# A change to a kernel

A Trainium2 kernel in raw Bass. Each change is traced through the code before it is run; then its result is given, and at the end why.

## The inputs

From the reference program:

~~~python
D_MODEL = 1024
BATCH = 1
SEQ = 256
DEPTH = 2
MIX_WIDTH = D_MODEL
M_HEADS = 4
M_HEAD_DIM = (MIX_WIDTH // 2) // M_HEADS
M_WIDTH = M_HEADS * M_HEAD_DIM
A_HEADS = 8
A_HEAD_DIM = (MIX_WIDTH - M_WIDTH) // A_HEADS
A_WIDTH = A_HEADS * A_HEAD_DIM
D_FF = 4 * D_MODEL
CONV_WIDTH = 5
M_CHUNK = 64
DILATED_PATTERNS = ((128, 1), (512, 4), (2048, 16))
BAND_BLOCK = 64
ROPE_THETA = 10000.0
NORM_EPS = 1e-6
NEG_INF = -1e30
IN_SPLITS = (M_WIDTH, M_WIDTH, M_WIDTH, M_WIDTH, 2 * M_HEADS, 2 * M_HEADS, A_WIDTH, A_WIDTH, A_WIDTH)
IN_WIDTH = 4 * M_WIDTH + 4 * M_HEADS + 3 * A_WIDTH
N_MIXERS = 2
POOL_WINDOWS = (2, 4, 8, 16)
POOL_GROUPS = len(POOL_WINDOWS)
POOL_GROUP_DIM = D_MODEL // POOL_GROUPS
N_HEADS = 16
N_KV_GROUPS = 4
HEADS_PER_GROUP = N_HEADS // N_KV_GROUPS
HEAD_DIM = D_MODEL // N_HEADS
Q_DIM = N_HEADS * HEAD_DIM
KV_DIM = N_KV_GROUPS * HEAD_DIM
N_BRANCHES = 3
IN_PROJ_DIM = Q_DIM + 2 * N_BRANCHES * KV_DIM + N_BRANCHES * N_HEADS
CMP_STRIDE = 16
def setup_inputs(seed=0):
    out = dict(first_inputs(seed))
    for name, value in second_inputs(seed + 1).items():
        if name != "x":
            out[name + "_2"] = value
    return out
def setup_inputs(seed=0):
    import zlib
    import numpy as np
    out = dict(_drawn_inputs(seed))
    spreads = {}
    factors = {'gate_i_b': 8.0,
     'head_norm_g': 3.848,
     'nsa_pe_k_2': 8.0,
     'nsa_w1_k_2': 3.085,
     'nsa_w2_k_2': 3.171,
     'nsa_pe_v_2': 3.909}
    for name, (base, spread) in spreads.items():
        noise = np.random.default_rng([zlib.crc32(name.encode()), seed]).standard_normal(out[name].shape)
        drawn = base * np.exp(spread * noise) if base else spread * noise
        out[name] = __import__('jax').numpy.asarray(drawn.astype(out[name].dtype))
    for name, factor in factors.items():
        out[name] = (out[name] * factor).astype(out[name].dtype)
    return out
~~~

## The kernel

This version passes the check below. Parts that the changes do not touch are left out, as marked.

~~~python
import math
from contextlib import ExitStack
import numpy as np
import concourse.bass as bass
from concourse import mybir
F32 = mybir.dt.float32
F32R = mybir.dt.float32r
I32 = mybir.dt.int32
ALU = mybir.AluOpType
ACT = mybir.ActivationFunctionType
AX = mybir.AxisListType
P = 128
S = 256
D = 1024
# ... lines 15 to 20 left out
N_EXP = 8
FE = 3584
# ... lines 23 to 74 left out
class Mark:
    def __init__(self, sem, value):
        self.sem, self.value = sem, value
# ... lines 78 to 83 left out
class Queues:
# ... lines 85 to 89 left out
        self.last = {}
        self.dcount = {}
        self.ends = []
# ... lines 93 to 95 left out
        self.last = {}
# ... lines 97 to 100 left out
    def add(self, eng, fn, waits, chain, own=None):
# ... lines 102 to 120 left out
    def v(self, fn, *w):
        return self.add("vector", fn, w, True)
    def a(self, fn, *w):
        return self.add("scalar", fn, w, True)
    def dma(self, eng, sem, out, in_, *w):
        n = self.dcount[sem] = self.dcount.get(sem, 0) + 16
        self.add(eng, lambda e: e.dma_start(out, in_).then_inc(sem, 16), w, False)
        return Mark(sem, n)
    def number(self):
        count = {}
        after = {}
        for part in self.parts:
# ... lines 133 to 135 left out
            ends = {}
            for eng in ("tensor", "vector", "scalar"):
                n = base.get(eng, 0)
                ops = [o for o in self.q.get((part, eng), []) if not o.own]
# ... lines 140 to 161 left out
    def emit(self, e, eng, part, seen):
        for op in self.q.get((part, eng), []):
# ... lines 164 to 173 left out
            if ins is not None and (op.used or op.own):
                ins.then_inc(op.sem, 1 + op.extra)
class Banks:
    def __init__(self, psum, numbers):
        self.psum, self.numbers, self.n = psum, numbers, 0
        self.free = {}
    def take(self):
        b = self.numbers[self.n % len(self.numbers)]
# ... lines 182 to 188 stand in the diff
        def sem(name):
            return ctx.enter_context(nc.semaphore(name))
        def sb(name, cols, dt=F32, rows=P):
            return ctx.enter_context(nc.sbuf_tensor(name, [rows, cols], dt))
        q = Queues(nc, {e: sem(f"s_{e}") for e in ("tensor", "vector", "scalar")})
        psum = ctx.enter_context(nc.psum_tensor("psum", [P, 8, 512], F32))
# ... lines 195 to 200 left out
        X = sb("X", 2 * D)[:].rearrange("p (t n) -> p t n", t=2)
# ... lines 202 to 206 left out
        EPS = sb("EPS", 2)
        TMP2 = sb("TMP2", 512)
        AR = sb("AR", 16416)
# ... lines 210 to 213 left out
        s_x, s_c, s_p, s_out = sem("s_x"), sem("s_c"), sem("s_p"), sem("s_out")
        s_hi, s_lo, s_use = sem("s_hi"), sem("s_lo"), sem("s_use")
        def C(name, rows=P):
            a, n = at[name]
            return cons[0:rows, a:a + n]
        def C2(name):
            return C(name).rearrange("p (t n) -> p t n", t=2)
# ... lines 221 to 226 left out
            small[0] = a + n
            return SML[:, a:a + n]
        units = []
# ... lines 230 to 235 stand in the diff
                return k * n
            def hi(e):
                if u >= len(units):
# ... lines 239 to 241 left out
                return e.activation(HI[:, h:h + n], ring[:, r:r + n], ACT.Copy)
# ... lines 243 to 256 left out
        def unit(src, k, n, defer=False):
# ... lines 258 to 270 left out
            return view(HI), view(LO), Mark(s_lo, u + 1), (s_use, u + 1)
        def group3(out_ap, trios, start, stop):
# ... lines 273 to 277 left out
                                       stop=stop and n == m - 1)
                        n += 1
                return ins
            return go
        def of(ready, t):
            return ready[t] if isinstance(ready, dict) else ready
        def gemm_cols(w, a, b, nt, ready, swap=0, major=False, mid=None):
            n = b - a
            kk = 4 if n > 256 else 8
            banks = [B4.take() for _ in range(nt)]
            us = []
            def part(k0, t):
                hv, lv, mk, own = us[k0 // kk]
                _, bank, fr = banks[t]
                ts = slice((t ^ swap) * P, (t ^ swap) * P + P)
                return q.pe(group3(bank[:, 0:n], [
                    (XTH[:, k0 + k, ts], XTL[:, k0 + k, ts], hv[:, k, :], lv[:, k, :])
                    for k in range(kk)], k0 == 0, k0 + kk == KB),
                    of(ready, t), mk, fr if k0 == 0 else None, own=own if t == nt - 1 else None)
            def get(k0):
                us.append(unit(w[k0 * P:(k0 + kk) * P, a:b].rearrange("(k p) n -> p k n", p=P),
                               kk, n, major and k0 + kk == KB))
            ops = {}
            if major:
                for k0 in range(0, KB, kk):
                    get(k0)
# ... lines 304 to 309 stand in the diff
                    for t in range(nt):
                        ops[t] = part(k0, t)
                    for f in (mid or {}).get(k0 // kk, ()):
                        f()
            return [(bk[0], bk[1][:, 0:n], ops[t]) for t, bk in enumerate(banks)]
        def gemm_rows(w, a, kb, hb, nt, acc, start, stop, ready, major=False):
            us, ops = [], {}
            def part(k0, t):
                hv, lv, mk, own = us[k0 // 2]
                ts = slice(t * P, t * P + P)
                for nh in range(2):
                    bk = acc[t * 2 + nh]
                    ns = slice(nh * 512, nh * 512 + 512)
# ... lines 323 to 345 left out
        def bcast(src, n):
            i = bc_n[0] % 2
            bc_n[0] += 1
            dst = bcs[:, i * D:i * D + n]
            mark = q.dma("gpsimd", s_bc[i], dst, src.partition_broadcast(P), bc_free[i])
            return i, dst, mark
        def bdone(i, op):
            bc_free[i] = op
# ... lines 354 to 374 left out
        B4 = Banks(psum, [0, 1, 2, 3])
        BA = [4, 5, 6, 7]
        acc_free = [None] * 8
        def mms(b, out_ap, pairs, *waits, start=True, stop=True):
            def go(e):
                for n, (l, r) in enumerate(pairs):
                    ins = e.matmul(out_ap, lhsT=l, rhs=r, start=start and n == 0,
                                   stop=stop and n == len(pairs) - 1)
                return ins
            return q.pe(go, *waits)
        def bc3(ap, n, axis=2):
            a = ap.unsqueeze(axis)
            sh = list(a.shape)
# ... lines 388 to 394 stand in the diff
                    def go(e, bank=bank, tt=tt, k0=k0):
                        for j in range(4):
                            ins = e.transpose(bank[:, j * P:(j + 1) * P], src(tt, k0 + j), ident)
# ... lines 398 to 404 stand in the diff
            op = None
            for k0 in range(0, KB, 4):
                b, bank, fr = B4.take()
                def go(e, bank=bank, k0=k0):
                    for j in range(4):
                        ins = e.transpose(bank[:, j * P:(j + 1) * P], src(k0 + j), ident)
                    return ins
                t = q.pe(go, ready, fr, m_id)
                pv = bank.rearrange("p (k s) -> p k s", k=4)
                xh = XTH[:, k0:k0 + 4, tt * P:(tt + 1) * P]
                xl = XTL[:, k0:k0 + 4, tt * P:(tt + 1) * P]
                h = q.a(lambda e, xh=xh, pv=pv: e.activation(xh, pv, ACT.Copy), t)
                op = q.v(lambda e, xh=xh, xl=xl, pv=pv: e.tensor_tensor(
# ... lines 418 to 424 stand in the diff
            if kind == "ln":
                bi, bv, mb = bcast(b, D)
            stat, ops = {}, {}
            dst = ROWS if kind == "rms" and cols else X
            def gather(t):
                st = sm(12) if kind == "ln" else sm(2)
                for nh in range(2):
                    o = source(t, nh)
                    xs = X[:, t, nh * 512:nh * 512 + 512]
                    if kind == "ln":
                        o = q.v(lambda e, xs=xs, nh=nh: e.bn_stats(st[:, nh * 6:nh * 6 + 6], xs), o)
# ... lines 436 to 439 left out
            def apply(t):
                st, o = stat[t]
# ... lines 442 to 450 left out
                else:
                    o = q.v(lambda e: e.tensor_tensor(mv[:, 0:1], st[:, 0:1], st[:, 1:2], ALU.add), o)
                    o = q.a(lambda e: e.activation(r, mv[:, 0:1], ACT.Sqrt, scale=1.0 / D,
                                                   bias=EPS[:, 1:2]), o)
                    q.v(lambda e: e.reciprocal(r, r), o)
                    ops[t] = q.v(lambda e: e.scalar_tensor_tensor(
                        dst[:, t, :], x, r, gv, ALU.mult, ALU.mult), mg)
            def turn(t):
                if cols:
                    done[t] = split_tile(lambda k: dst[:, t, k * P:(k + 1) * P], t, ops[t])
            done = {}
            gather(0)
            apply(0)
            flush()
# ... lines 465 to 471 stand in the diff
            return (done if cols else ops), ops[1]
        def rope(src, dst, nh, cos, sin, tmp, *ready):
            s1, s2 = src[:, :, 0:32], src[:, :, 32:64]
            o1, o2 = dst[:, :, 0:32], dst[:, :, 32:64]
            t = tmp[:, 0:nh * 64].rearrange("p (h c) -> p h c", h=nh)
            cb, nb = bc3(cos, nh, 1), bc3(sin, nh, 1)
            q.v(lambda e: e.tensor_tensor(o1, s1, cb, ALU.mult), *ready)
            q.v(lambda e: e.tensor_tensor(o2, s2, cb, ALU.mult))
            q.v(lambda e: e.tensor_tensor(t[:, :, 0:32], s2, nb, ALU.mult))
            last = q.v(lambda e: e.tensor_tensor(t[:, :, 32:64], s1, nb, ALU.mult))
            q.v(lambda e: e.tensor_tensor(o1, o1, t[:, :, 0:32], ALU.subtract))
            op = q.v(lambda e: e.tensor_tensor(o2, o2, t[:, :, 32:64], ALU.add))
            return last, op
        def project_out(w, yt_ready, alpha):
            out = {}
            for nh in range(2):
                for tt, r in enumerate(gemm_cols(w, nh * 512, nh * 512 + 512, 2, yt_ready,
                                                 major=True)):
                    out[(tt, nh)] = r
            def source(tt, nh):
                k, bank, o = out[(tt, nh)]
                xs = X[:, tt, nh * 512:nh * 512 + 512]
                op = q.v(lambda e: e.scalar_tensor_tensor(
                    xs, xs, alpha, bank, ALU.mult, ALU.add), o)
                B4.give(k, op)
                return op
            return source
        GS = AR[:, 4096:6144].rearrange("p (b t n) -> p b t n", b=2, t=2)
        def network(nt, chunks, wu, second, wd, acc, ready, swap=0, mid=None):
            nc_ = len(chunks)
            hh_free, ht_free = [None, None], [None, None]
            hh, ht = {}, {}
            def up(c):
# ... lines 505 to 507 left out
                for tt, (k, bank, o) in enumerate(
                        gemm_cols(wu, a, a + n, nt, ready, swap, nt == 2 and c == 0)):
# ... lines 510 to 525 left out
            def turn(c):
                a, n = chunks[c]
                hb = c % 2
                nb = n // P
                for tt in range(nt):
                    b, bank, fr = B4.take()
                    def go(e, bank=bank, tt=tt):
                        for j in range(nb):
                            ins = e.transpose(bank[:, j * P:(j + 1) * P],
                                              GS[:, hb, tt, j * P:(j + 1) * P], ident)
                        return ins
                    t = q.pe(go, hh[(c, tt)], fr)
                    pv = bank[:, 0:n].rearrange("p (j s) -> p j s", j=nb)
                    xh = HTH[:, hb, 0:nb, tt * P:(tt + 1) * P]
                    xl = HTL[:, hb, 0:nb, tt * P:(tt + 1) * P]
                    h = q.a(lambda e, xh=xh, pv=pv: e.activation(xh, pv, ACT.Copy), t, ht_free[hb])
                    op = q.v(lambda e, xh=xh, xl=xl, pv=pv: e.tensor_tensor(
                        xl, pv, xh.bitcast(F32), ALU.subtract), h)
                    B4.give(b, op)
                hh_free[hb] = t
                ht[c] = op
# ... lines 547 to 571 left out
        def softmax_block(bank, nk, nh, mask, cnt, scale, W, fr_b, o):
            pv = bank.rearrange("p (h k) -> p h k", h=nh)
# ... lines 574 to 580 left out
            if cnt is not None:
                o = q.v(lambda e: e.tensor_tensor(w3, w3, bc3(cnt, nh, 1), ALU.mult), o)
            o = q.v(lambda e: e.tensor_reduce(l, w3, AX.X, ALU.add), o)
            return rd, o, l
        def transposed_block(blocks, PT, o, fr_pt):
            b, bank, fr = B4.take()
            nb = len(blocks)
            def go(e):
                for i, src in enumerate(blocks):
                    ins = e.transpose(bank[:, i * P:(i + 1) * P], src, ident)
                return ins
            t = q.pe(go, o, fr)
# ... lines 593 to 599 stand in the diff
            probs, turned = {}, {}
            def weigh(n):
                qt, b = todo[n]
                nk = P if (causal and qt == 0) else S
                L = res[qt][0]
                k, bank, fr = B4.take()
                o = mms(k, bank[:, 0:2 * nk], [(qT[:, b, qt * P:(qt + 1) * P],
                                                kz(b)[:, :, 0:nk])], ready, fr)
                W = W4[:, n % 4, 0:2 * nk]
# ... lines 609 to 620 left out
            def turn(n):
                W, kt, o = probs[n]
                t, c = transposed_block([W[:, i * P:(i + 1) * P] for i in range(2 * kt)],
                                        PT2[:, n % 2, :], o, ptfree[n % 2])
                wfree[n % 4] = t
                turned[n] = c
            def gather(n):
                qt, b = todo[n]
                kt = probs[n][1]
                for h in range(2):
                    head = 2 * b + h
                    ob = obanks[qt][head // 8]
                    col = (head % 8) * 64
                    PT = PT2[:, n % 2, :]
                    last = mms(ob, psum[:, ob, col:col + 64],
                               [(PT[:, (h * kt + i) * P:(h * kt + i + 1) * P], v(i, head))
                                for i in range(kt)], turned[n], acc_free[ob])
                ptfree[n % 2] = last
                res[qt][1] = last
# ... lines 640 to 645 stand in the diff
                        heads(todo[n - 3][0], *res[todo[n - 3][0]])
                if 2 <= n < len(todo) + 2:
                    turn(n - 2)
        def hybrid(l, source):
            w_in = d["w_in"][l]
            xr, xop = norm("rms", d["norm1_g"][l], None, source,
                           loaded=None if l else g_first)
            A = lambda a, n: AR[:, a:a + n]
            two = lambda r: r.rearrange("p (t n) -> p t n", t=2)
            PADW = S + 4
            pad = A(0, 8 * PADW).rearrange("p (b s) -> p b s", b=8)
            kz = A(2080, 2048).rearrange("p (b h s) -> p b h s", b=4, h=2)
# ... lines 658 to 662 left out
            qT = A(9248, 1024).rearrange("p (b s) -> p b s", b=4)
            Y = two(A(10272, 2048))
            W2 = two(A(12320, 2048))
            W4 = A(12320, 2048).rearrange("p (t n) -> p t n", t=4)
# ... lines 667 to 674 stand in the diff
            def project(part):
                for tt, (k, bank, o) in enumerate(
                        gemm_cols(w_in, part * 512, part * 512 + 512, 2, xr, major=part == 0)):
                    c = q.a(lambda e, tt=tt, bank=bank: e.activation(
                        raw[part][:, tt, :], bank, ACT.Copy), o)
                    B4.give(k, c)
                    rop[(part, tt)] = c
            def conv(part):
                for tt in range(2):
                    b, bank, fr = B4.take()
# ... lines 685 to 690 left out
                    c = q.a(lambda e, tt=tt, bank=bank: e.activation(
                        pad[:, part * 4:part * 4 + 4, 2 + tt * P:2 + tt * P + P],
                        bank.rearrange("p (b s) -> p b s", b=4), ACT.Copy), t)
                    B4.give(b, c)
                for j in range(part * 4, part * 4 + 4):
                    q.v(lambda e, j=j: e.tensor_scalar(
                        qk[:, j, :], pad[:, j, 0:S], cw[:, l, j, 0:1], None, ALU.mult), c, m_p)
                    for k in range(1, 5):
                        o2 = q.v(lambda e, j=j, k=k: e.scalar_tensor_tensor(
                            qk[:, j, :], pad[:, j, k:k + S], cw[:, l, j, k:k + 1], qk[:, j, :],
                            ALU.mult, ALU.add))
# ... lines 702 to 707 stand in the diff
                q.v(lambda e, tt=tt, bank=bank: e.tensor_tensor(
                    G[:, tt, 0:8], bank[:, 0:8], PR("gib")[:, l * 8:l * 8 + 8], ALU.add), o, m_p)
                g_op = q.v(lambda e, tt=tt, bank=bank: e.tensor_tensor(
                    G[:, tt, 8:16], bank[:, 8:16], PR("gfb")[:, l * 8:l * 8 + 8], ALU.add))
                B4.give(k, g_op)
            f = G[:, :, 8:16]
            ab, ex, ln, LF, CC, BB = (sm(16).rearrange("p (t g) -> p t g", t=2) for _ in range(6))
            o = q.v(lambda e: e.scalar_tensor_tensor(ab, f, -1.0, f, ALU.mult, ALU.max), g_op)
            o = q.a(lambda e: e.activation(ex, ab, ACT.Exp, scale=-1.0), o)
# ... lines 717 to 754 left out
            for qt in range(2):
                for hp in range(2):
                    b, bank, fr = B4.take()
                    def sc(e, qt=qt, hp=hp, bank=bank):
# ... lines 759 to 765 left out
                    qs_op = q.a(lambda e, qt=qt, hp=hp, bank=bank: e.activation(
                        qks[:, qt, hp * 512:(hp + 1) * 512], bank, ACT.Copy,
                        scale=1.0 / math.sqrt(128.0)), o, conv_done)
# ... lines 769 to 773 left out
            def weigh(n):
# ... lines 775 to 787 left out
                mask = C2("mask_b" if dr else "mask_f")
# ... lines 789 to 791 left out
                for hp in range(2):
                    pv = psum[:, cbb[hp], :].rearrange("p (h k) -> p h k", h=2)
# ... lines 794 to 818 left out
            def turn(n):
                k0, k1 = ranges[n]
                kt = (k1 - k0) // P
                W, w_op = logw[n][0], multiplied[n]
                cs = []
                for hp in range(0, 4, 2):
                    t, c = transposed_block(
                        [W[:, (h * kt + i) * P:(h * kt + i + 1) * P]
                         for h in (hp, hp + 1) for i in range(kt)], PT2[:, hp // 2, :], w_op,
                        ptf[hp // 2])
                    cs.append(c)
                wf[n % 2] = t
                turned[n] = cs
            def gather(n):
# ... lines 833 to 847 left out
                hm = HM[:, qt, :].rearrange("p (h k) -> p h k", h=4)
                if dr == 0:
                    r = q.v(lambda e: e.tensor_tensor(hm, ov, bc3(en, P), ALU.mult), o)
                else:
                    tm = TM[:, 0:512].rearrange("p (h k) -> p h k", h=4)
# ... lines 853 to 861 left out
            for dst, c0 in ((aq, 2064), (ak, 2576)):
                for tt, (k, bank, o) in enumerate(gemm_cols(w_in, c0, c0 + 512, 2, xr, mid=mids[c0])):
                    rd, aop = rope(bank.rearrange("p (h c) -> p h c", h=8),
                                   dst[:, tt, :].rearrange("p (h c) -> p h c", h=8), 8,
                                   C2("cos")[:, tt, :], C2("sin")[:, tt, :], TM[:, 0:512], o, m_c)
                    B4.give(k, rd)
                weigh(1 + (c0 > 2064))
            for tt, (k, bank, o) in enumerate(gemm_cols(
                    w_in, 3088, 3600, 2, xr,
                    mid={0: stage((turn, 1), (products, 2)), 1: stage((gather, 1))})):
                av_op = q.a(lambda e, tt=tt, bank=bank: e.activation(av[:, tt, :], bank, ACT.Copy), o)
                B4.give(k, av_op)
            weigh(3)
            qt_op = to_cols(lambda tt, k: aq[:, tt, k * P:(k + 1) * P],
                            lambda k0, nb, tt: qT[:, k0:k0 + nb, tt * P:(tt + 1) * P], 4, aop)
# ... lines 877 to 883 stand in the diff
                    for j in range(4):
                        ins = e.transpose(bank[:, j * P:(j + 1) * P], ak[:, tt, j * P:(j + 1) * P],
                                          ident)
# ... lines 887 to 915 stand in the diff
                ob = (BA[0], BA[2])[qt]
                y_ops[qt] = acc_free[ob] = q.v(lambda e: e.tensor_tensor(
# ... lines 918 to 941 stand in the diff
                    for h in range(2):
                        k = kp * 2 + h
                        for jt in range(2):
                            ins = e.matmul(bank[:, h * S:(h + 1) * S],
                                           lhsT=X[:, jt, k * P:(k + 1) * P], rhs=pm[:, jt, k // 2, :],
                                           start=jt == 0, stop=jt == 1)
                    return ins
                o = q.pe(go, ready, mk, fr)
                c = q.v(lambda e, kp=kp, bank=bank: e.tensor_copy(
                    PX[:, kp * 2:kp * 2 + 2, :], bank.rearrange("p (k s) -> p k s", k=2)), o)
                B4.give(b, c)
# ... lines 953 to 973 left out
            xc, _ = norm("ln", d["ln_g_2"][0, 0], d["ln_b_2"][0, 0], mixed)
            chunks = [(c * 512, min(512, FF2 - c * 512)) for c in range(6)]
            last = network(2, chunks, d["ffn_w_gu_2"][0], FF2, d["ffn_w_down_2"][0], BA, xc)
            return norm("ln", d["ln_g_2"][0, 1], d["ln_b_2"][0, 1], residual(ALPHA, last))[0]
        def nsa(xc):
            w_in = d["nsa_w_in_2"][0]
            A = lambda a, n: AR[:, a:a + n]
            two = lambda r: r.rearrange("p (t n) -> p t n", t=2)
            Q = two(A(0, 2048))
            KZ = [A(0, 2048).rearrange("p (g h s) -> p g h s", g=4, h=2),
# ... lines 984 to 986 left out
            qT = A(5120, 2048).rearrange("p (b s) -> p b s", b=8)
            V = [two(A(7168, 512)), two(A(7680, 512))]
            Y = two(A(8192, 2048))
            W2 = two(A(10240, 1024))
            W4 = A(10240, 2048).rearrange("p (t n) -> p t n", t=4)
            PT2 = two(A(12288, 1024))
            TM = A(14336, 1024)
# ... lines 994 to 1017 left out
            qt_op = to_cols(lambda tt, k: Q[:, tt, k * P:(k + 1) * P],
                            lambda k0, nb, tt: qT[:, k0:k0 + nb, tt * P:(tt + 1) * P], 8,
                            [q_op, c_op])
            for kind, a in enumerate((1536, 2048)):
                for tt, (k, bank, o) in enumerate(gemm_cols(w_in, a, a + 512, 2, xc)):
# ... lines 1023 to 1026 left out
                    v_op = q.v(lambda e, kind=kind, tt=tt, bank=bank: e.tensor_copy(
# ... lines 1028 to 1037 left out
            for kind in range(2):
                pe3 = bc3(PR(("pek", "pev")[kind]), 2)
                both(CBH[:, kind, :, 60:62], CBL[:, kind, :, 60:62], pe3, m_p, gt_op)
                for gp in range(2):
# ... lines 1042 to 1051 left out
                    pv = bank.rearrange("p (g n r c) -> p g n r c", g=2, n=16, r=8)
                    todo = []
                    for c in range(2):
                        ps = slice(64 * c, 64 * c + 64)
                        for a in range(2):
                            cv = [z[ps, kind, 8 * a:8 * a + 8, gp * 30:gp * 30 + 30].rearrange(
                                "p r (g n) -> p r g n", g=2) for z in (CBH, CBL)]
                            src = pv[ps, :, a:a + 15, :, c].rearrange("p g n r -> p r g n")
                            todo.append((cv, src))
                    for cv, src in todo:
                        h = q.a(lambda e, cv=cv, src=src: e.activation(cv[0], src, ACT.Copy), t)
                    for cv, src in todo:
# ... lines 1064 to 1071 stand in the diff
                        for g in range(4):
                            ins = e.transpose(bank[:, g * P:(g + 1) * P],
                                              KR[kind][:, tt, g * P:(g + 1) * P], ident)
# ... lines 1075 to 1085 stand in the diff
            for kind, (w1n, w2n, pen) in enumerate((("nsa_w1_k_2", "nsa_w2_k_2", "pek"),
                                                    ("nsa_w1_v_2", "nsa_w2_v_2", "pev"))):
                w1h, w1l, mk, own1 = unit(d[w1n][0].rearrange("(r p) n -> p r n", p=P), 16, P)
                w2h, w2l, mk2, own2 = unit(d[w2n][0].unsqueeze(1), 1, 64)
                w2 = [w2h.bitcast(F32)[:, 0, :], w2l.bitcast(F32)[:, 0, :]]
                b, bank, fr = B4.take()
                def go(e, kind=kind, w1h=w1h, w1l=w1l, bank=bank):
                    for r in range(16):
                        for n, (a, b_) in enumerate(((w1h, CBH), (w1h, CBL), (w1l, CBH))):
# ... lines 1095 to 1134 left out
            for qt in range(2):
                b, bank, fr = B4.take()
                def sc(e, qt=qt, bank=bank):
# ... lines 1138 to 1175 left out
            y_ops = {}
            for kind in range(2):
                def heads(qt, L, last, kind=kind):
                    q.v(lambda e: e.reciprocal(L, L), last)
                    q.v(lambda e: e.tensor_tensor(
                        L, L, GT[:, qt, :].rearrange("p (h b) -> p h b", b=3)[:, :, 1 + kind],
                        ALU.mult))
                    for hb in range(2):
                        ob = BA[qt * 2 + hb]
                        tm = TM[:, 0:512].rearrange("p (h c) -> p h c", h=8)
                        acc_free[ob] = q.v(lambda e, ob=ob, hb=hb, tm=tm: e.tensor_tensor(
                            tm, psum[:, ob, :].rearrange("p (h c) -> p h c", h=8),
                            bc3(L[:, hb * 8:hb * 8 + 8], 64), ALU.mult), last)
                        y_ops[qt] = q.v(lambda e, hb=hb: e.tensor_tensor(
                            Y[:, qt, hb * 512:hb * 512 + 512], Y[:, qt, hb * 512:hb * 512 + 512],
                            TM[:, 0:512], ALU.add))
# ... lines 1192 to 1200 stand in the diff
        YA = A_(0, 2048).rearrange("p (t n) -> p t n", t=2)
        SEL = A_(2816, 16).rearrange("p (t n) -> p t n", t=2)
        CMB = A_(2832, 16).rearrange("p (t n) -> p t n", t=2)
# ... lines 1204 to 1207 left out
        RK = A_(3136, 16).rearrange("p (t n) -> p t n", t=2)
        PL = A_(6144, 2 * 2 * S).rearrange("p (b t n) -> p b t n", b=2, t=2)
        PW = A_(7168, 2 * S).rearrange("p (t n) -> p t n", t=2)
# ... lines 1211 to 1217 stand in the diff
            for tt in range(2):
                lg = LG[:, tt, :]
                a = bc3(lg, 8, 1)
                b = bc3(lg, 8, 2)
# ... lines 1222 to 1226 left out
                q.v(lambda e, m3=m3: e.tensor_tensor(m3, bc3(idx, 8, 1), bc3(idx, 8, 2), ALU.is_lt))
                q.v(lambda e, m2=m2, m3=m3: e.tensor_tensor(m2, m2, m3, ALU.mult))
# ... lines 1229 to 1250 left out
            o = q.pe(cum, o, fr)
            q.v(lambda e, bank=bank: e.tensor_copy(
                POS, bank[:, 0:16].rearrange("p (t n) -> p t n", t=2)), o)
# ... lines 1254 to 1260 stand in the diff
            xb = x % 2
            for tt in range(2):
                q.v(lambda e, tt=tt: e.tensor_scalar(
                    PL[:, xb, tt, :], C("iota"), POS[:, tt, x:x + 1], SEL[:, tt, x:x + 1],
                    ALU.is_equal, ALU.mult))
                pl_done[x] = q.v(lambda e, tt=tt: e.tensor_scalar(
                    PW[:, tt, :], PL[:, xb, tt, :], CMB[:, tt, x:x + 1], None, ALU.mult))
        def turn_lists(x, *ready):
            b, bank, fr = B4.take()
# ... lines 1270 to 1279 left out
        def fetch(x, st, half, *ready):
            hs = slice(half * P, half * P + P)
            for k0 in range(0, KB, 4):
                b, bank, fr = B4.take()
                def go(e, k0=k0, bank=bank):
                    for j in range(4):
                        for tt in range(2):
                            ins = e.matmul(bank[:, j * P:(j + 1) * P],
                                           lhsT=X[:, tt, (k0 + j) * P:(k0 + j + 1) * P],
                                           rhs=PL[:, x % 2, tt, st * P:(st + 1) * P],
                                           start=tt == 0, stop=tt == 1)
                    return ins
                t = q.pe(go, fr, *ready)
                pv = bank.rearrange("p (k s) -> p k s", k=4)
                xh, xl = XTH[:, k0:k0 + 4, hs], XTL[:, k0:k0 + 4, hs]
                h = q.a(lambda e, xh=xh, pv=pv: e.activation(xh, pv, ACT.Copy), t)
                op = q.v(lambda e, xh=xh, xl=xl, pv=pv: e.tensor_tensor(
# ... lines 1297 to 1303 stand in the diff
                    YE[:, st, ns], psum[:, acc[nh], :], ACT.Copy), ready)
                acc_free[acc[nh]] = ye
                for tt in range(2):
                    b, bank, fr = B4.take()
# ... lines 1308 to 1317 stand in the diff
            half = x % 2
            done = ready
            if nt == 2:
                done = [ready, fetch(x, 1, 1 - half, ready)]
            acc = pair(x) + (pair(x + 1) if nt == 2 else [])
            free = [ready]
# ... lines 1324 to 1330 stand in the diff
                for tt in range(2):
                    q.v(lambda e, tt=tt: e.scalar_tensor_tensor(
                        YA[:, tt, :], X[:, tt, :], ALPHA, YA[:, tt, :], ALU.mult, ALU.add))
            mid = {0: before}
            if x + 1 < N_EXP:
                mid[1] = lambda: turn_lists(x + 1, *free)
                mid[6 if nt == 2 else 2] = lambda: fetch(x + 1, 0, 1 - half, pl_done[x + 1])
            else:
                mid[2] = residue
            last = network(nt, [(c * 512, 512) for c in range(7)], d["moe_w_gu_2"][0, x], FE,
# ... lines 1341 to 1344 left out
        def settle(name):
            ends = [q.end(name, "vector"), q.end(name, "scalar"), q.end(name, "tensor")]
            for b in range(8):
                B4.free[b] = ends
                acc_free[b] = ends
            return ends
        q.v(lambda e: e.memset(EPS[:, 0:1], 1e-5))
        q.v(lambda e: e.memset(EPS[:, 1:2], 1e-6))
# ... lines 1353 to 1355 left out
        op = nsa(op)
        f_op = route(op)
        f_op.used = True
# ... lines 1359 to 1364 stand in the diff
            for side in range(2):
                unit_n[0], B4.n = state
                B4.free = {b: ends for b in range(8)}
                for b in range(8):
                    acc_free[b] = ends
                q.enter((f"expert{x}", side))
                expert(x, side + 1, ends)
            B4.n = 0
            ends = settle(f"expert{x}")
# ... lines 1374 to 1383 stand in the diff
            i = u % NSLOT
            q.dma("sync", s_ring[i], ring[:, i * UNIT:i * UNIT + k * n].rearrange(
                "p (k n) -> p k n", k=k), src, Mark(s_lo, u - NSLOT + 1))
        for t in range(2):
            q.dma("sync", s_out, out[0, t * P:(t + 1) * P, :], X[:, t, :], outs[t])
# ... lines 1389 to 1409 left out
        def _(e):
            run("sync", e)
        @block.tensor
        def _(e):
            run("tensor", e)
        @block.vector
        def _(e):
            run("vector", e)
        @block.scalar
        def _(e):
            run("scalar", e)
        @block.gpsimd
        def _(e):
# ... lines 1423 to 1451 left out
~~~

## The check

Each version is built for the chip and then run in the instruction-level simulator with its race detector on. The run must end, and the outputs must be finite and agree with the reference within bounds. A version can fail by a data race, a semaphore race, a deadlock, NaN or inf, wrong values, a read of memory that it has not written, or a refusal by the build. The simulator fills memory that was never written with NaN and refuses most reads of bytes that still belong to an earlier tile.

## Change 1, to the kernel above

~~~diff
--- before.py
+++ after.py
@@ -182,7 +182,7 @@
         self.n += 1
         return b, self.psum[:, b, :], self.free.get(b)
     def give(self, b, *ops):
-        self.free[b] = ops[-1]
+        self.free[b] = list(ops)
 def build(nc, d, out, tables):
     at, cons_cols, pool_cols = tables
     with ExitStack() as ctx:
@@ -230,6 +230,7 @@
         unit_n = [0]
         AHEAD = 2
         held = []
+        late = []
         def split(u):
             def sizes():
                 src, k, n = units[u]
@@ -304,6 +305,8 @@
                 for t in range(nt):
                     for k0 in range(0, KB, kk):
                         ops[t] = part(k0, t)
+                    while late:
+                        late.pop(0)()
             else:
                 for k0 in range(0, KB, kk):
                     get(k0)
@@ -388,7 +391,6 @@
             sh[axis] = n
             return a.to_broadcast(sh)
         def to_cols(src, dst, nblk, ready):
-            op = None
             for tt in range(2):
                 for k0 in range(0, nblk, 4):
                     b, bank, fr = B4.take()
@@ -398,7 +400,8 @@
                         return ins
                     t = q.pe(go, ready, fr, m_id)
                     pv = bank.rearrange("p (k s) -> p k s", k=4)
-                    op = q.v(lambda e, pv=pv, k0=k0, tt=tt: e.tensor_copy(dst(k0, 4, tt), pv), t)
+                    op = q.a(lambda e, pv=pv, k0=k0, tt=tt: e.activation(
+                        dst(k0, 4, tt), pv, ACT.Copy), t)
                     B4.give(b, op)
             return op
         def split_tile(src, tt, ready):
@@ -418,7 +421,13 @@
                     xl, pv, xh.bitcast(F32), ALU.subtract), h)
                 B4.give(b, op)
             return op
-        TMP = AR[:, 0:1024]
+        def split_both(rows, ready):
+            done = {}
+            def tile(t):
+                done[t] = split_tile(lambda k: rows[:, t, k * P:(k + 1) * P], t, ready[t])
+            tile(0)
+            late.append(lambda: tile(1))
+            return done
         ROWS = AR[:, 0:2048].rearrange("p (t n) -> p t n", t=2)
         def norm(kind, g, b, source, cols=True, loaded=None):
             gi, gv, mg = loaded or bcast(g, D)
@@ -465,7 +474,7 @@
             gather(1)
             turn(0)
             apply(1)
-            turn(1)
+            late.append(lambda: turn(1))
             bdone(gi, ops[1])
             if kind == "ln":
                 bdone(bi, ops[1])
@@ -593,7 +602,7 @@
             c = q.a(lambda e: e.activation(PT[:, 0:nb * P], bank[:, 0:nb * P], ACT.Copy), t, fr_pt)
             B4.give(b, c)
             return t, c
-        def attention(nblk, qT, kz, v, mask, causal, W4, PT2, obanks, ready, heads):
+        def attention(nblk, qT, kz, v, mask, causal, W4, PT2, obanks, ready, heads, mid=None):
             res = [[sm(2 * nblk), None] for _ in range(2)]
             todo = [(qt, b) for qt in range(2) for b in range(nblk)]
             wfree, ptfree = [None] * 4, [None] * 2
@@ -640,6 +649,8 @@
             for n in range(len(todo) + 3):
                 if n < len(todo):
                     weigh(n)
+                if mid is not None and n in mid:
+                    mid[n]()
                 if n >= 3:
                     gather(n - 3)
                     if todo[n - 3][1] == nblk - 1:
@@ -667,8 +678,6 @@
             PT2 = two(A(14368, 1024))
             HM = Y[:, :, 0:512]
             TM = A(15392, 1024)
-            q.v(lambda e: e.memset(pad[:, :, 0:2], 0.0), xr[0], xr[1])
-            q.v(lambda e: e.memset(pad[:, :, PADW - 2:PADW], 0.0))
             cw = PR("cw").rearrange("p (l b k) -> p l b k", l=2, b=8)
             raw = [two(A(12320, 1024)), two(A(13344, 1024))]
             rop = {}
@@ -702,6 +711,8 @@
                 return o2, q.a(lambda e: e.activation(
                     qk[:, part * 4:part * 4 + 4, :], qk[:, part * 4:part * 4 + 4, :], ACT.Silu), o2)
             project(0)
+            q.v(lambda e: e.memset(pad[:, :, 0:2], 0.0), xr[0], xr[1])
+            q.v(lambda e: e.memset(pad[:, :, PADW - 2:PADW], 0.0))
             project(1)
             G = sm(32).rearrange("p (t g) -> p t g", t=2)
             for tt, (k, bank, o) in enumerate(gemm_cols(w_in, 2048, 2064, 2, xr)):
@@ -877,7 +888,8 @@
             turn(2)
             products(3)
             gather(2)
-            q.v(lambda e: e.memset(kz, 0.0), qs_op)
+            z_op = q.v(lambda e: e.memset(kz, 0.0), qs_op)
+            kz_ops = []
             for tt in range(2):
                 b, bank, fr = B4.take()
                 def go(e, tt=tt, bank=bank):
@@ -887,29 +899,28 @@
                     return ins
                 t = q.pe(go, aop, fr)
                 pv = bank.rearrange("p (k s) -> p k s", k=4)
-                q.v(lambda e, tt=tt, pv=pv: e.tensor_copy(
-                    kz[0:64, :, 0, tt * P:(tt + 1) * P], pv[0:64]), t)
-                kz_op = q.v(lambda e, tt=tt, pv=pv: e.tensor_copy(
-                    kz[64:128, :, 1, tt * P:(tt + 1) * P], pv[64:128]))
-                B4.give(b, kz_op)
+                kz_ops.append(q.a(lambda e, tt=tt, pv=pv: e.activation(
+                    kz[0:64, :, 0, tt * P:(tt + 1) * P], pv[0:64], ACT.Copy), t, z_op))
+                kz_ops.append(q.v(lambda e, tt=tt, pv=pv: e.tensor_copy(
+                    kz[64:128, :, 1, tt * P:(tt + 1) * P], pv[64:128]), t))
+                B4.give(b, *kz_ops[-2:])
             turn(3)
             gather(3)
             gi, hg, mg = bcast(d["head_norm_g"][l], 512)
-            for qt in range(2):
+            def head_norm(qt):
                 hm = HM[:, qt, :].rearrange("p (h k) -> p h k", h=4)
                 tm = TM[:, 0:512].rearrange("p (h k) -> p h k", h=4)
                 ss = sm(4)
-                q.v(lambda e, hm=hm, tm=tm: e.tensor_tensor(tm, hm, hm, ALU.mult))
-                q.v(lambda e, tm=tm, ss=ss: e.tensor_reduce(ss, tm, AX.X, ALU.add))
-                o = q.v(lambda e, ss=ss: e.tensor_scalar(ss, ss, 1.0 / P, 1e-6, ALU.mult, ALU.add))
-                o = q.a(lambda e, ss=ss: e.activation(ss, ss, ACT.Sqrt), o)
-                q.v(lambda e, ss=ss: e.reciprocal(ss, ss), o)
-                q.v(lambda e, hm=hm, ss=ss: e.tensor_tensor(hm, hm, bc3(ss, P), ALU.mult))
-                o = q.v(lambda e, qt=qt: e.tensor_tensor(HM[:, qt, :], HM[:, qt, :], hg, ALU.mult),
+                q.v(lambda e: e.tensor_tensor(tm, hm, hm, ALU.mult))
+                o = q.v(lambda e: e.tensor_reduce(ss, tm, AX.X, ALU.add))
+                o = q.a(lambda e: e.activation(ss, ss, ACT.Sqrt, scale=1.0 / P, bias=EPS[:, 1:2]), o)
+                q.v(lambda e: e.reciprocal(ss, ss), o)
+                q.v(lambda e: e.tensor_tensor(hm, hm, bc3(ss, P), ALU.mult))
+                o = q.v(lambda e: e.tensor_tensor(HM[:, qt, :], HM[:, qt, :], hg, ALU.mult),
                         mg, mo_op)
-                ym = q.v(lambda e, qt=qt: e.tensor_tensor(
+                q.v(lambda e: e.tensor_tensor(
                     Y[:, qt, 0:512], HM[:, qt, :], mo[:, qt, :], ALU.mult))
-            bdone(gi, o)
+                bdone(gi, o)
             y_ops = {}
             def heads(qt, L, last):
                 q.v(lambda e: e.reciprocal(L, L), last)
@@ -918,24 +929,31 @@
                     Y[:, qt, 512:1024].rearrange("p (h c) -> p h c", h=8),
                     psum[:, ob, :].rearrange("p (h c) -> p h c", h=8), bc3(L, 64), ALU.mult), last)
             attention(4, qT, lambda b: kz[:, b, :, :], lambda i, h: av[:, i, h * 64:h * 64 + 64],
-                            C2("mask_a"), False, W4, PT2, [[BA[0]], [BA[2]]], [kz_op, av_op], heads)
-            yt = {tt: split_tile(lambda k, tt=tt: Y[:, tt, k * P:(k + 1) * P], tt, y_ops[tt])
-                  for tt in range(2)}
+                            C2("mask_a"), False, W4, PT2, [[BA[0]], [BA[2]]], [kz_ops, av_op, qt_op], heads,
+                      {1: lambda: head_norm(0), 4: lambda: head_norm(1)})
+            yt = split_both(Y, y_ops)
             xo = project_out(d["w_out"][l], yt, 1.0)
-            xr, _ = norm("rms", d["norm2_g"][l], None, xo)
+            xr, xop = norm("rms", d["norm2_g"][l], None, xo)
+            if l == 1:
+                load_pool(xop)
             last = network(2, [(c * 512, 512) for c in range(8)], d["w_up"][l], 0, d["w_down"][l],
                            BA, xr)
             return residual(1.0, last)
+        pool_in = {}
+        def load_pool(ready):
+            for name, a, n, src in (("sc", 8704, D, d["pool_scale_2"][0].partition_broadcast(P)),
+                                    ("pm", 10752, 2048, d["poolm"])):
+                pool_in[name] = AR[:, a:a + n], q.dma("gpsimd", s_p, AR[:, a:a + n], src, ready)
+            pw = AR[:, 6656:8704].rearrange("p (g n) -> p g n", g=8)
+            pool_in["pw"] = pw, q.dma("gpsimd", s_c, pw, d["pool_w_2"][0].rearrange(
+                "g (c p) n -> p (g c) n", p=P), ready)
         def pool_layer(source):
             ready = list(norm("rms", d["final_g"], None, source, False)[0].values())
-            sc = AR[:, 8704:9728]
-            ms = q.dma("gpsimd", s_p, sc, d["pool_scale_2"][0].partition_broadcast(P), ready)
-            pm = AR[:, 4608:6656].rearrange("p (t g s) -> p t g s", t=2, g=4)
-            mk = q.dma("gpsimd", s_p, AR[:, 4608:6656], d["poolm"], ready)
+            sc, ms = pool_in["sc"]
+            pm, mk = pool_in["pm"]
+            pm = pm.rearrange("p (t g s) -> p t g s", t=2, g=4)
             PX = AR[:, 2048:4096].rearrange("p (k s) -> p k s", k=8)
-            pw = AR[:, 6656:8704].rearrange("p (g n) -> p g n", g=8)
-            mk2 = q.dma("gpsimd", s_c, pw, d["pool_w_2"][0].rearrange("g (c p) n -> p (g c) n", p=P),
-                        ready)
+            pw, mk2 = pool_in["pw"]
             for kp in range(4):
                 b, bank, fr = B4.take()
                 def go(e, kp=kp, bank=bank):
@@ -1064,8 +1082,9 @@
                         cb_op = q.v(lambda e, cv=cv, src=src: e.tensor_tensor(
                             cv[1], src, cv[0].bitcast(F32), ALU.subtract), h)
                     B4.give(b, cb_op)
+            kz_ops = []
             for kind in range(2):
-                q.v(lambda e, kind=kind: e.memset(KZ[kind], 0.0), qt_op)
+                z_op = q.v(lambda e, kind=kind: e.memset(KZ[kind], 0.0), qt_op)
                 for tt in range(2):
                     b, bank, fr = B4.take()
                     def go(e, kind=kind, tt=tt, bank=bank):
@@ -1075,11 +1094,11 @@
                         return ins
                     t = q.pe(go, k_op, fr)
                     pv = bank.rearrange("p (k s) -> p k s", k=4)
-                    q.v(lambda e, kind=kind, tt=tt, pv=pv: e.tensor_copy(
-                        KZ[kind][0:64, :, 0, tt * P:(tt + 1) * P], pv[0:64]), t)
-                    kz_op = q.v(lambda e, kind=kind, tt=tt, pv=pv: e.tensor_copy(
-                        KZ[kind][64:128, :, 1, tt * P:(tt + 1) * P], pv[64:128]))
-                    B4.give(b, kz_op)
+                    kz_ops.append(q.a(lambda e, kind=kind, tt=tt, pv=pv: e.activation(
+                        KZ[kind][0:64, :, 0, tt * P:(tt + 1) * P], pv[0:64], ACT.Copy), t, z_op))
+                    kz_ops.append(q.v(lambda e, kind=kind, tt=tt, pv=pv: e.tensor_copy(
+                        KZ[kind][64:128, :, 1, tt * P:(tt + 1) * P], pv[64:128]), t))
+                    B4.give(b, *kz_ops[-2:])
             q.v(lambda e: e.memset(HID, 0.0))
             q.v(lambda e: e.memset(KZC, 0.0))
             z_op = q.v(lambda e: e.memset(VBD, 0.0))
@@ -1192,9 +1211,8 @@
                 attention(8, qT, lambda b, kind=kind: KZ[kind][:, b // 2, :, :],
                           lambda i, h, kind=kind: V[kind][:, i, (h // 4) * 64:(h // 4) * 64 + 64],
                           C2("mask_f"), True, W4, PT2, [BA[0:2], BA[2:4]],
-                          [kz_op, v_op] if kind == 0 else list(y_ops.values()), heads)
-            yt = {tt: split_tile(lambda k, tt=tt: Y[:, tt, k * P:(k + 1) * P], tt, y_ops[tt])
-                  for tt in range(2)}
+                          [kz_ops, v_op, qt_op] if kind == 0 else list(y_ops.values()), heads)
+            yt = split_both(Y, y_ops)
             xo = project_out(d["nsa_w_out_2"][0], yt, ALPHA)
             return norm("ln", d["ln_g_2"][1, 0], d["ln_b_2"][1, 0], xo)[0]
         A_ = lambda a, n: AR[:, a:a + n]
@@ -1211,7 +1229,8 @@
         PB = A_(7680, 2 * 2 * S).rearrange("p (b t n) -> p b t n", b=2, t=2)
         YE = A_(8704, 2048).rearrange("p (t n) -> p t n", t=2)
         def route(xc):
-            for tt, (k, bank, o) in enumerate(gemm_cols(d["moe_router_2"][0], 0, 8, 2, xc)):
+            for tt, (k, bank, o) in enumerate(gemm_cols(
+                    d["moe_router_2"][0], 0, 8, 2, xc, major=True)):
                 r = q.v(lambda e, tt=tt, bank=bank: e.tensor_copy(LG[:, tt, :], bank), o)
                 B4.give(k, r)
             idx = C("iota")[:, 0:8]
@@ -1254,7 +1273,6 @@
             f_op = q.v(lambda e, bank=bank: e.tensor_scalar(
                 flag[0:1, :], bank[0:1, 16:24], P + 0.5, None, ALU.is_gt))
             B4.give(k, f_op)
-            q.v(lambda e: e.memset(YA, 0.0))
             return f_op
         pl_done = {}
         def lists(x):
@@ -1297,7 +1315,7 @@
                     xl, pv, xh.bitcast(F32), ALU.subtract), h)
                 B4.give(b, op)
             return op
-        def scatter(x, st, acc, ready, dst=None):
+        def scatter(x, st, acc, ready):
             for nh in range(2):
                 ns = slice(nh * 512, nh * 512 + 512)
                 ye = q.a(lambda e, nh=nh, ns=ns: e.activation(
@@ -1308,10 +1326,9 @@
                     o = mms(b, bank, [(PB[:, x % 2, st, tt * P:(tt + 1) * P], YE[:, st, ns])],
                             ye, fr)
                     y = YA[:, tt, ns]
-                    z = y if dst is None else dst[:, tt, ns]
-                    r = q.v(lambda e, y=y, z=z, bank=bank: e.tensor_tensor(z, y, bank, ALU.add), o)
+                    r = q.v(lambda e, y=y, bank=bank: e.tensor_tensor(y, y, bank, ALU.add), o)
                     B4.give(b, r)
-            return r, o
+            return o
         def pair(x):
             return BA[(x % 2) * 2:(x % 2) * 2 + 2]
         def expert(x, nt, ready):
@@ -1324,7 +1341,7 @@
             before_last = Mark(s_use, unit_n[0])
             def before():
                 if x > 0:
-                    free.append(scatter(x - 1, 0, pair(x - 1), [ready, before_last])[1])
+                    free.append(scatter(x - 1, 0, pair(x - 1), [ready, before_last]))
                 if x + 1 < N_EXP:
                     lists(x + 1)
             def residue():
@@ -1359,6 +1376,7 @@
         lists(0)
         turn_lists(0)
         fetch(0, 0, 0, pl_done[0])
+        q.v(lambda e: e.memset(YA, 0.0))
         ends = settle("first")
         for x in range(N_EXP):
             state = unit_n[0], B4.n
@@ -1374,10 +1392,15 @@
         q.enter("last")
         x7 = {}
         def scattered(t, nh):
+            x, acc, done = N_EXP - 1, pair(N_EXP - 1), [ends, Mark(s_use, unit_n[0])]
             if not x7:
-                scatter(N_EXP - 1, 0, pair(N_EXP - 1), [ends, Mark(s_use, unit_n[0])], X)
-                x7[0] = q.last["vector"]
-            return x7[0]
+                for h in range(2):
+                    x7[h] = q.a(lambda e, h=h: e.activation(
+                        YE[:, 0, h * 512:h * 512 + 512], psum[:, acc[h], :], ACT.Copy), done)
+            ns = slice(nh * 512, nh * 512 + 512)
+            b, bank, fr = B4.take()
+            o = mms(b, bank, [(PB[:, x % 2, 0, t * P:(t + 1) * P], YE[:, 0, ns])], x7[nh], fr)
+            return q.v(lambda e: e.tensor_tensor(X[:, t, ns], YA[:, t, ns], bank, ALU.add), o)
         outs, op = norm("ln", d["ln_g_2"][1, 1], d["ln_b_2"][1, 1], scattered, False)
         q.part = "first"
         for u, (src, k, n) in enumerate(units):
~~~

### Trace

1. The hunks, in order.
- `give` keeps a list of ops per bank.
- New list `late`, drained in the `major` branch of `gemm_cols` after each tile's parts.
- `to_cols` copies PSUM on ScalarE.
- `TMP` removed, `split_both` added, `norm` defers `turn(1)`.
- `attention` gains `mid`.
- The `pad` memsets move behind `project(0)`.
- The `kz` copies in `hybrid` are split: partitions 0:64 on ScalarE, 64:128 on VectorE, one B4 bank.
- `head_norm` runs at attention steps 1 and 4; eps moves into the Sqrt bias.
- `load_pool`: three GpSimd DMAs into AR 8704:9728, 10752:12800 (`s_p`) and 6656:8704 (`s_c`), issued before the layer-1 `network`.
- The same `KZ` split in `nsa`; `qt_op` joins the ready lists.
- `route` uses `major=True`; the `YA` memset moves; `scatter` loses `dst`; `scattered` is rewritten.

2. Is every deferred `turn(1)` run before `ready[1]` is read? In the major branch t=0 runs `part(k0, 0)` with `of(ready, 0)`, then `while late: late.pop(0)()` fills `done[1]`, then t=1 reads it from the same dict.
- After norm1: `project(0)` has `major=part == 0`.
- After `split_both`: `project_out` has `major=True`.
- After norm2 and the first ln: `network(2, ...)`, `up(0)` passes `nt == 2 and c == 0`.
- After `nsa`'s last norm: `route`, now major. There n=8, kk=8, one unit, two tiles.
- The first gemm of `nsa` is in lines left out.
- With `cols=False` the deferred `turn(1)` does nothing when drained.
The moved memsets read `xr[1]` after `project(0)` has drained `late`, so the key exists.

3. Banks under the deferral. `project(0)` takes two banks, say 0 and 1. The deferred `split_tile` takes 2 and 3 (k0 = 0, 4) and gives them back. No held bank is retaken. In `project_out`, nh=0 takes 0 and 1, the drain 2 and 3, and nh=1 takes 0 and 1 again. Are those still unread? `source(tt, nh)` reads them only later, inside `norm`, after `project_out` has returned.

4. Following that through `Banks.take`: `b = self.numbers[self.n % 4]`, `free.get(b)`. Let n = m on entry.
- nh=0: `banks = [B4.take() for _ in range(nt)]` gives m, m+1.
- t=0 parts, then the drain runs `tile(1)`, whose `split_tile` loops `range(0, KB, 4)` with KB = 8: banks m+2 and m+3.
- nh=1: m+4 and m+5, which modulo 4 are m and m+1.
Before the change both `split_tile` calls came earlier, so the four outputs held m..m+3, distinct. Now `out[(0,1)]` shares a bank with `out[(0,0)]`, and `out[(1,1)]` with `out[(1,0)]`.

5. What orders the nh=1 matmuls? They wait on `fr if k0 == 0`, the old `free[m]`, since `B4.give(k, op)` for nh=0 happens only in `source`, traced later. The first matmul has start set (`k0 == 0`) and overwrites `bank[:, 0:512]`. The reader `scalar_tensor_tensor(xs, xs, alpha, bank, ...)` for (0,0) names only `o` as a wait, the last nh=0, t=0 part. TensorE then runs nh=0 t=1 and goes on to nh=1 t=0 into bank m. No mark of that VectorE read is among its waits.
- Could weight marks order it? `mk` is `Mark(s_lo, u + 1)`, from the hi/lo split. The nh=1 units are traced inside `project_out`, before `source`, so their marks precede the read and cannot follow it.
- So the VectorE read of bank m and the nh=1 TensorE write to bank m are unordered, or, if the deferred split places the read behind them, the read takes columns 512:1024 of the product in place of 0:512.
- The read at (0,0) names `o` of nh=0 only, and nothing printed makes it wait for the nh=1 matmul. A write and read with no edge is a data race.

6. The `kz` split in `hybrid`, which comes earlier in program order. For tt=0, after `t`: ScalarE reads `pv[0:64]`, VectorE reads `pv[64:128]`, both waiting on `t`. The Trainium skill, "PSUM — Partial Sum Buffer", states that two engines collide on the same bank and quadrant, reads included, and that different quadrants of one bank run clean. ScalarE touches quadrants 0 and 1, VectorE 2 and 3, so they are disjoint. The ScalarE write of `kz` waits on `z_op`; VectorE follows its memset by chain. `B4.give(b, *kz_ops[-2:])` now keeps both readers. `kz_ops` holds a list inside the ready list; how `add` flattens nested waits is left out, though `[ready, before_last]` with `ready = ends` is nested already.

7. `to_cols` on ScalarE. The `attention` calls that read `qT` in `hybrid` and, for kind 0, in `nsa` now list `qt_op` in ready, the last of a chained sequence. In `hybrid` `qT` is AR 9248:10272; whether it has other earlier users turns on lines left out. In `nsa` the memset of `KZ[0]` over `Q` waits on `qt_op`, which follows the transposes of `Q`.

8. `head_norm`. `sqrt(ss/128 + 1e-6)` matches the old pair, `EPS[:, 1:2]` being 1e-6. All `Y[:, qt, 0:512]` writes are chained on VectorE, those of `head_norm` at steps 1 and 4. `heads(0)` comes at n=6 (`todo[3]`), `heads(1)` at n=10, so `y_ops` follows both. `TM` at 15392 does not overlap `W4` or `PT2` (12320:15392).

9. `load_pool`. `sc` and `pm` share `s_p`: marks N+16 and N+32. The "DMA: Bandwidth & Descriptors" page of the Trainium skill warns that a wait at the lower count can be filled by the second DMA. The old code issued the same two back to back on `s_p`; who waits on `ms` is left out. The destinations 6656:9728 and 10752:12800 avoid `GS` (4096:6144) and `ROWS` (0:2048). They overlap `qT`, `Y` (10272:12320) and `W4`. `xop` is `ops[1]` of norm2, downstream of `project_out` t=1, which waited for `tile(1)`'s reads of `Y`. This comes after layer 0 in any case.

10. The tail. `memset(YA)` now follows `fetch`; `YA` overlaps `ROWS`, unused by the ln norm, and `settle("first")` follows. `scattered` takes four B4 banks once each, with `fr` from `settle`, and reads `YE` behind `x7[nh]`.

11. Weighing. The `kz` split closes on disjoint quadrants. The bank reuse in `project_out` follows from printed lines on every schedule, first in layer 0: the drain consumes two banks between the nh=0 and nh=1 takes, and nh=1 writes banks whose VectorE readers it never waits for. The race detector should report that unordered PSUM access before any output comparison; wrong values are the fallback.

Verdict before the run: it fails with a data race (chance of passing: 4 in 100).

### Result

The version failed with a data race.

~~~text
PsumBankConflict: PSUM bank conflict (core 0): DVE READ(psum) and the earlier PE WRITE(psum) both use PSUM bank 0, partitions 0-31, and nothing orders them: the earlier instruction is PE instruction #662 and engine DVE is only synchronized with PE instructions through #640.
Prior Instruction I-1784 :  PE Matmult out=[dt.float32@psum_set:[[4096, 128], [1, 512]]] in=[dt.float32r@HI_set+1536:[[6144, 128], [1, 512]], dt.float32r@XTH_set+1792:[[2048, 128], [1, 128]]] start_tensor_calc=False stop_tensor_calc=False tile_size=(128, 128) tile_position=(0, 0) 
Current Instruction I-21563 : DVE TensorScalarPtr wait:S[s_vector]>=177 out=[dt.float32@X_set:[[2048, 128], [1, 512]]] in=[dt.float32@X_set:[[2048, 128], [1, 512]], 1, dt.float32@psum_set:[[4096, 128], [1, 512]]] op0=AluOpType.mult reverse0=False op1=AluOpType.add reverse1=False apply_transpose=False is_tensor_scalar_addr=False is_scalar_tensor_tensor=True is_tensor_tensor_scan=False negate_second_output=False  update:S[s_vector]++1
~~~

## Trying a fix

Steps 4 and 5 found this: PE #662 (I-1784, XTH_set+1792, k=7 of tile 0) is the nh=1 write into bank 0, and DVE I-21563 is source(0, 0), synchronized only through #640. The nh=1 takes must skip both held banks. Separately, route's deferred split likely needs flush() before the branches.

~~~diff
--- before.py
+++ after.py
@@ -498,4 +498,6 @@
                                                  major=True)):
                     out[(tt, nh)] = r
+                if nh == 0:
+                    B4.n += 2
             def source(tt, nh):
                 k, bank, o = out[(tt, nh)]
@@ -1234,4 +1236,5 @@
                 r = q.v(lambda e, tt=tt, bank=bank: e.tensor_copy(LG[:, tt, :], bank), o)
                 B4.give(k, r)
+            flush()
             idx = C("iota")[:, 0:8]
             for tt in range(2):
~~~

With m held for nh=0, the skip gives nh=1 banks m+2 and m+3, which wait for split_tile through free; four outputs stay distinct, and gather(1) precedes turn(0)'s takes. In route, major=True likely leaves a split in held, which flush() places before q.enter, once for both sides. Both additions only use existing order. Left-out lines, the shared s_p marks and faults later than this early stop remain the risk. Chance of passing: 77 in 100.

The patched version passed the check.

The run shows that with both additions no race, deadlock or wrong value was reported in the simulator on the paths it executed; the version was not run on a chip. The `B4.n += 2` cures the fault and keeps the deferral. It is tied to a drain of exactly two takes, so another tile in `late` would break it. The `flush()` in `route` guessed at left-out lines, so its need is unproven. The semaphore `s_p`, shared by `sc` and `pm`, is a further risk on a chip if the reader of `sc` waits on `ms` alone; that reader is in lines left out.

## Why change 1 failed

When a bank is taken from a rotation, `take` protects it only by the release mark that is already stored for it. `project_out` holds its outputs until `source`, traced later, so a take that comes round to one of them gets a stale `free` entry.

A chip is exposed too. The nh=1 group can overwrite the nh=0 result before it is read, and the Trainium skill, "PSUM — Partial Sum Buffer", states that two engines on one bank and quadrant at the same time raise a collision error, and that colliding reads return wrong data.

The trace in hindsight. Steps 4 and 5 decided it, and both hold. The message settles the choice left open in steps 5 and 11: the bank conflict is reported before any wrong values.

Steps 2, 6, 7 and 9 rested on left-out lines: the first gemm of `nsa`, nested waits in `add`, any other earlier users of `qT`, and the waiter on `ms`. The patched version keeps those parts unchanged, so the simulator accepts them. The shared `s_p` of step 9 stays unsettled for a chip.

The trace did not ask what `major=True` in `route` leaves in `held` when the branches begin; the run, with `flush()` added, does not answer it.

To carry over. When deferred work is moved into the middle of code that draws PSUM banks from a round-robin pool, recount the takes modulo the pool size. Check every bank that is still held for a reader traced later, since its release mark does not yet exist.
